# A change to a kernel

A Trainium2 kernel in Tile. Each change is traced through the code before it is run; then its result is given, and at the end why.

## The reference

~~~python
import jax, jax.numpy as jnp
from jax import lax
import numpy as np
D_MODEL = 1024
BATCH = 1
SEQ = 1024
DEPTH = 1
D_PLE = 256
HEAD_DIM = 64
ROPE_DIM = HEAD_DIM // 4
ROPE_THETA = 500000.0
N_HEADS_A = 8
N_HEADS_B = 8
WIDTH_A = N_HEADS_A * HEAD_DIM
WIDTH_B = N_HEADS_B * HEAD_DIM
N_IDX_HEADS = 8
IDX_DIM = 64
TOPK_MAX = 256
Q_BLOCK = 128
EPS = 1e-6
NEG = -1e30
SPLITS = (WIDTH_A, HEAD_DIM, HEAD_DIM, WIDTH_A,
          N_IDX_HEADS * IDX_DIM, IDX_DIM, N_IDX_HEADS,
          WIDTH_B, WIDTH_B, WIDTH_B, N_HEADS_B, WIDTH_B)
D_IN = sum(SPLITS)
kernel_name = "hybrid_dsa_fox_gated_block"
def _offsets():
    offs, acc = [], 0
    for w in SPLITS[:-1]:
        acc += w
        offs.append(acc)
    return offs
def rmsnorm(x, g):
    xf = x.astype(jnp.float32)
    y = xf * lax.rsqrt(jnp.mean(xf * xf, axis=-1, keepdims=True) + EPS) * g.astype(jnp.float32)
    return y.astype(x.dtype)
def partial_rope(x, pos):
    half = ROPE_DIM // 2
    freqs = ROPE_THETA ** (-jnp.arange(half, dtype=jnp.float32) / half)
    ang = pos.astype(jnp.float32)[:, None] * freqs[None, :]
    cos = jnp.cos(ang)[None, :, None, :]
    sin = jnp.sin(ang)[None, :, None, :]
    x1 = x[..., :half].astype(jnp.float32)
    x2 = x[..., half:ROPE_DIM].astype(jnp.float32)
    rot = jnp.concatenate([x1 * cos - x2 * sin, x2 * cos + x1 * sin], axis=-1).astype(x.dtype)
    return jnp.concatenate([rot, x[..., ROPE_DIM:]], axis=-1)
def to_blocks(t):
    B, S = t.shape[:2]
    t = t.reshape((B, S // Q_BLOCK, Q_BLOCK) + t.shape[2:])
    return jnp.moveaxis(t, 1, 0)
def from_blocks(t):
    t = jnp.moveaxis(t, 0, 1)
    return t.reshape((t.shape[0], t.shape[1] * t.shape[2]) + t.shape[3:])
def dsa_branch(qa, ka, va, qi, ki, wi):
    B, S = ka.shape[:2]
    topk = min(TOPK_MAX, S // 4)
    nb = S // Q_BLOCK
    key_pos = jnp.arange(S)
    scale = HEAD_DIM ** -0.5
    def block(args):
        blk, q_blk, qi_blk, wi_blk = args
        q_pos = blk * Q_BLOCK + jnp.arange(Q_BLOCK)
        causal = key_pos[None, :] <= q_pos[:, None]
        dots = jnp.einsum('bqhd,bsd->bqhs', qi_blk, ki)
        score = jnp.einsum('bqhs,bqh->bqs', jax.nn.relu(dots).astype(jnp.float32),
                           wi_blk.astype(jnp.float32))
        score = jnp.where(causal[None], score, -jnp.inf)
        _, sel = lax.top_k(score, topk)
        k_sel = jax.vmap(lambda k, i: k[i])(ka, sel)
        v_sel = jax.vmap(lambda v, i: v[i])(va, sel)
        logits = jnp.einsum('bqhd,bqkd->bhqk', q_blk, k_sel).astype(jnp.float32) * scale
        valid = sel <= q_pos[None, :, None]
        logits = jnp.where(valid[:, None], logits, NEG)
        probs = jax.nn.softmax(logits, axis=-1).astype(v_sel.dtype)
        return jnp.einsum('bhqk,bqkd->bqhd', probs, v_sel)
    out = lax.map(block, (jnp.arange(nb), to_blocks(qa), to_blocks(qi), to_blocks(wi)))
    return from_blocks(out)
def fox_branch(qb, kb, vb, log_f):
    B, S = qb.shape[:2]
    nb = S // Q_BLOCK
    key_pos = jnp.arange(S)
    scale = HEAD_DIM ** -0.5
    c = jnp.cumsum(log_f, axis=1)
    c_k = jnp.transpose(c, (0, 2, 1))
    def block(args):
        blk, q_blk, cq_blk = args
        q_pos = blk * Q_BLOCK + jnp.arange(Q_BLOCK)
        causal = key_pos[None, :] <= q_pos[:, None]
        logits = jnp.einsum('bqhd,bshd->bhqs', q_blk, kb).astype(jnp.float32) * scale
        logits = logits + jnp.transpose(cq_blk, (0, 2, 1))[..., None] - c_k[:, :, None, :]
        logits = jnp.where(causal[None, None], logits, NEG)
        probs = jax.nn.softmax(logits, axis=-1).astype(vb.dtype)
        return jnp.einsum('bhqs,bshd->bqhd', probs, vb)
    out = lax.map(block, (jnp.arange(nb), to_blocks(qb), to_blocks(c)))
    return from_blocks(out)
def setup_inputs(seed: int = 0) -> dict:
    key = jax.random.key(seed)
    ks = jax.random.split(key, 14)
    f32 = jnp.float32
    nrm = lambda k, shape, fan_in: jax.random.normal(k, shape, f32) * (fan_in ** -0.5)
    x = jax.random.normal(ks[0], (BATCH, SEQ, D_MODEL), f32)
    p = jax.random.normal(ks[1], (DEPTH, BATCH, SEQ, D_PLE), f32)
    w_in = nrm(ks[2], (DEPTH, D_MODEL, D_IN), D_MODEL)
    b_forget = jax.random.uniform(ks[3], (DEPTH, N_HEADS_B), f32, 1.0, 5.0)
    w_branch_a = nrm(ks[4], (DEPTH, WIDTH_A, D_MODEL), WIDTH_A)
    w_branch_b = nrm(ks[5], (DEPTH, WIDTH_B, D_MODEL), WIDTH_B)
    w_merge = nrm(ks[6], (DEPTH, D_MODEL, 2 * D_MODEL), D_MODEL)
    w_out = nrm(ks[7], (DEPTH, D_MODEL, D_MODEL), D_MODEL)
    g_pre = 1.0 + 0.02 * jax.random.normal(ks[8], (DEPTH, D_MODEL), f32)
    g_post = 1.0 + 0.02 * jax.random.normal(ks[9], (DEPTH, D_MODEL), f32)
    w_ple = nrm(ks[10], (DEPTH, D_PLE, D_MODEL), D_PLE)
    w_ple_gate = nrm(ks[11], (DEPTH, D_MODEL, D_MODEL), D_MODEL)
    g_ple = 1.0 + 0.02 * jax.random.normal(ks[12], (DEPTH, D_MODEL), f32)
    return {"x": x, "p": p, "w_in": w_in, "b_forget": b_forget,
            "w_branch_a": w_branch_a, "w_branch_b": w_branch_b, "w_merge": w_merge,
            "w_out": w_out, "g_pre": g_pre, "g_post": g_post, "w_ple": w_ple,
            "w_ple_gate": w_ple_gate, "g_ple": g_ple}
def reference(x, p, w_in, b_forget, w_branch_a, w_branch_b, w_merge, w_out,
              g_pre, g_post, w_ple, w_ple_gate, g_ple):
    B, S, _ = x.shape
    pos = jnp.arange(S)
    offs = _offsets()
    idx_scale = (N_IDX_HEADS ** -0.5) * (IDX_DIM ** -0.5)
    for i in range(DEPTH):
        h = rmsnorm(x, g_pre[i])
        proj = h @ w_in[i]
        (qa, ka, va, gate_a, qi, ki, wi, qb, kb, vb, fb, gate_b) = jnp.split(proj, offs, axis=-1)
        qa = partial_rope(qa.reshape(B, S, N_HEADS_A, HEAD_DIM), pos)
        ka = partial_rope(ka.reshape(B, S, 1, HEAD_DIM), pos).reshape(B, S, HEAD_DIM)
        qi = partial_rope(qi.reshape(B, S, N_IDX_HEADS, IDX_DIM), pos)
        ki = partial_rope(ki.reshape(B, S, 1, IDX_DIM), pos).reshape(B, S, IDX_DIM)
        wi = wi * idx_scale
        att_a = dsa_branch(qa, ka, va, qi, ki, wi).reshape(B, S, WIDTH_A)
        y_a = (att_a * jax.nn.silu(gate_a)) @ w_branch_a[i]
        log_f = jax.nn.log_sigmoid(fb.astype(jnp.float32) + b_forget[i].astype(jnp.float32))
        att_b = fox_branch(qb.reshape(B, S, N_HEADS_B, HEAD_DIM),
                           kb.reshape(B, S, N_HEADS_B, HEAD_DIM),
                           vb.reshape(B, S, N_HEADS_B, HEAD_DIM), log_f).reshape(B, S, WIDTH_B)
        y_b = (att_b * jax.nn.silu(gate_b)) @ w_branch_b[i]
        m_a, m_b = jnp.split(jax.nn.sigmoid(h @ w_merge[i]), 2, axis=-1)
        out = (m_a * y_a + m_b * y_b) @ w_out[i]
        x = x + rmsnorm(out, g_post[i])
        e = p[i] @ w_ple[i]
        gate = jax.nn.sigmoid(x @ w_ple_gate[i])
        x = x + rmsnorm(gate * e, g_ple[i])
    return x
_drawn_inputs = setup_inputs
def setup_inputs(seed=0):
    import zlib
    import numpy as np
    out = dict(_drawn_inputs(seed))
    spreads = {}
    factors = {'g_post': 14.755, 'g_ple': 20.0}
    for name, (base, spread) in spreads.items():
        noise = np.random.default_rng([zlib.crc32(name.encode()), seed]).standard_normal(out[name].shape)
        drawn = base * np.exp(spread * noise) if base else spread * noise
        out[name] = __import__('jax').numpy.asarray(drawn.astype(out[name].dtype))
    for name, factor in factors.items():
        out[name] = (out[name] * factor).astype(out[name].dtype)
    return out
~~~

## The kernel

This version passes the check below. Parts that the changes do not touch are left out, as marked.

~~~python
import heapq
import re
from contextlib import ExitStack
import numpy as np
import concourse.bass as bass
import concourse.tile as tile
from concourse import mybir
from concourse._compat import with_exitstack
from concourse.masks import make_identity
F32 = mybir.dt.float32
F32R = mybir.dt.float32r
BF16 = mybir.dt.bfloat16
I32 = mybir.dt.int32
AF = mybir.ActivationFunctionType
ALU = mybir.AluOpType
PSUM = bass.MemoryType.PSUM
DRAM = bass.MemoryType.DRAM
P = 128
S = 1024
D = 1024
NB = S // P
KC = D // P
HD = 64
TOPK = 256
EPS = 1e-6
NEG = -1e30
LOW = -1e38
C_QA, C_KA, C_GA = 0, 512, 640
C_QI, C_KI = 1152, 1664
C_QB, C_KB, C_VB, C_FB, C_GB = 1736, 2248, 2760, 3272, 3280
IDX_SCALE = (8 ** -0.5) * (64 ** -0.5)
ACT_FROM = 5
SIZE = {F32: 4, F32R: 4, I32: 4, BF16: 2}
KB_R, KB_F = 124, 74
AHEAD = 1
GRAIN = 256
class VTile:
    def __init__(self, space, shape, dtype, group, name):
        self.space, self.shape, self.dtype, self.group, self.name = space, tuple(shape), dtype, group, name
        free = shape[1:] if space != "D" else shape
        self.n = int(np.prod(free))
        self.bytes = self.n * SIZE[dtype]
        self.writer = np.full((2, self.n), -1, np.int64)
        self.readers = []
        self.left = 0
        self.off = None
        self.end = 0.0
        self.real = None
def _axes(pattern):
    return [g[1:-1].split() if g[0] == "(" else [g] for g in re.findall(r"\([^)]*\)|\S+", pattern)]
class Ref:
    def __init__(self, t, chain, rows, idx, dtype):
        self.t, self.chain, self.rows, self.idx, self.dtype = t, chain, rows, idx, dtype
    @property
    def shape(self):
        if self.t.space == "D":
            return self.idx.shape
        return (self.rows[1] - self.rows[0],) + self.idx.shape[1:]
    def _new(self, step, idx, rows=None, dtype=None):
        return Ref(self.t, self.chain + (step,), rows or self.rows, idx, dtype or self.dtype)
    def __getitem__(self, key):
        key = key if isinstance(key, tuple) else (key,)
        if self.t.space == "D":
            return self._new(("__getitem__", (key,), {}), self.idx[key])
        a, b, _ = key[0].indices(self.rows[1] - self.rows[0])
        rows = (self.rows[0] + a, self.rows[0] + b)
        return self._new(("__getitem__", (key,), {}), self.idx[(slice(None),) + key[1:]], rows)
    def bitcast(self, dt):
        return self._new(("bitcast", (dt,), {}), self.idx, dtype=dt)
    def unsqueeze(self, ax):
        return self._new(("unsqueeze", (ax,), {}), np.expand_dims(self.idx, ax))
    def broadcast_to(self, shape):
        return self._new(("broadcast_to", (shape,), {}), np.broadcast_to(self.idx, (1,) + tuple(shape[1:])))
    def partition_broadcast(self, n):
        return self._new(("partition_broadcast", (n,), {}), self.idx)
    def rearrange(self, pattern, **sizes):
        lhs, rhs = (_axes(q) for q in pattern.split("->"))
        size, shape = dict(sizes), []
        for grp, n in zip(lhs, self.idx.shape):
            known = int(np.prod([size[a] for a in grp if a in size]))
            for a in grp:
                size.setdefault(a, n // known)
            shape += [size[a] for a in grp]
        flat = [a for grp in lhs for a in grp]
        idx = self.idx.reshape(shape).transpose([flat.index(a) for grp in rhs for a in grp])
        idx = idx.reshape([int(np.prod([size[a] for a in grp])) for grp in rhs])
        return self._new(("rearrange", (pattern,), sizes), idx)
    def real(self):
        ap = self.t.real
        for name, a, k in self.chain:
            ap = getattr(ap, name)(*a, **k)
        return ap
    def cover(self):
        if self.t.space == "D":
            return (0,), np.unique(self.idx)
        halves = tuple(h for h in (0, 1) if self.rows[0] < 64 * (h + 1) and self.rows[1] > 64 * h)
        return halves, np.unique(self.idx)
class Op:
    def __init__(self, n, prio):
        self.n, self.prio = n, prio
        self.var = []
        self.deps = set()
        self.tiles = []
        self.succ = []
ENGINES = ("T", "V", "A", "G", "S")
LAT = {"T": 170.0, "V": 150.0, "A": 180.0, "G": 170.0, "S": 0.0, "D": 60.0}
DMA_FIXED, DMA_RATE = 2000.0, 300.0
SQRT_SET = 1300.0
def _cost(eng, method, a, k):
    if method == "dma_start":
        return 1000.0 if eng == "G" else 60.0
    out = k.get("out", a[0] if a else None)
    n = int(np.prod(out.shape[1:]))
    ins = [q for q in list(a[1:]) + list(k.values()) if isinstance(q, Ref)]
    if eng == "T":
        if method == "transpose":
            return 107.0 if a[1].dtype == F32 else 54.0
        rate = 4 if k["rhs"].dtype == F32 else 1
        m = k["lhsT"].shape[1]
        return max(n / 2.4 * rate, 107.0 if m > 64 else 54.0) + 1
    if eng == "A":
        c = n * 0.833 + 55
        if isinstance(k.get("bias"), Ref):
            c += 45
        if "accum_out" in k:
            c += 45
        return c
    if eng == "G":
        return 150 + n * (2.39 if len(ins) > 1 else 1.2 if method == "affine_select" else 3.57)
    psum = any(q.t.space == "P" for q in ins + [out])
    if method == "reciprocal":
        return 69 + 6.25 * n
    if method in ("tensor_copy", "tensor_scalar", "tensor_scalar_mul", "tensor_scalar_add", "tensor_scalar_min",
                  "memset") and not psum:
        return 69 + n * (1.16 if "accum_out" in k else 0.52)
    return 69 + 1.04 * n
class Program:
    def __init__(self, tc, quota):
        self.tc, self.nc = tc, tc.nc
        self.quota = quota
        self.ops, self.tiles = [], []
        self.base, self.phase, self.seq = 0, 0, 0
        self.open_group = None
        self.T, self.V, self.A, self.G, self.S = (_Eng(self, e) for e in ENGINES)
    def tile(self, shape, dtype, group, name, space=None):
        space = space or {F32R: "R"}.get(dtype, "F")
        t = VTile(space, shape, dtype, group, name)
        self.tiles.append(t)
        free = t.shape[1:] if space != "D" else t.shape
        idx = np.arange(t.n).reshape(((1,) if space != "D" else ()) + free)
        return Ref(t, (), (0, P), idx, dtype)
    def psum(self, shape, group, name, dtype=F32):
        return self.tile(shape, dtype, group, name, "P")
    def const(self, real, dtype=None):
        t = VTile("C", tuple(real.shape), dtype or F32, None, "c")
        t.real = real
        return Ref(t, (), (0, P), np.arange(t.n).reshape((1,) + t.shape[1:]), t.dtype)
    def dram(self, pool, shape, name):
        t = VTile("D", shape, F32, None, name)
        t.real = pool.tile(list(shape), F32, name=name)
        return Ref(t, (), None, np.arange(t.n).reshape(t.shape), F32)
    def _touch(self, op, ref, write):
        t = ref.t
        if t not in op.tiles:
            op.tiles.append(t)
            t.left += 1
        halves, idx = ref.cover()
        for h in halves:
            w = t.writer[h, idx]
            op.deps.update(np.unique(w).tolist())
            if write:
                keep = []
                for o, hs, ridx in t.readers:
                    if h in hs and np.intersect1d(ridx, idx, assume_unique=True).size:
                        op.deps.add(o)
                        if len(hs) == 1 and len(ridx) <= len(idx) and np.isin(ridx, idx).all():
                            continue
                    keep.append((o, hs, ridx))
# ... lines 179 to 184 left out
    def _op(self):
        op = Op(len(self.ops), self.base + self.seq)
        op.phase = self.phase
        self.seq += 1
        self.ops.append(op)
        return op
    def rec(self, calls, hold=()):
        op = self.open_group
        if op is None:
            op = self._op()
        _, method, a, k = calls[0]
        outs = [k["out"] if "out" in k else a[0]]
        if "accum_out" in k:
            outs.append(k["accum_out"])
        seen = [id(q) for q in outs]
        ins = [q for q in list(a) + list(k.values()) if isinstance(q, Ref) and id(q) not in seen]
        for q in ins:
            self._touch(op, q, False)
        for q in outs:
            if isinstance(q, Ref):
                self._touch(op, q, True)
        for t in hold:
            if t.t not in op.tiles:
                op.tiles.append(t.t)
                t.t.left += 1
        if not op.var:
            op.var = [(e, []) for e, _, _, _ in calls]
        for (e, m, a_, k_), (_, lst) in zip(calls, op.var):
            lst.append((m, a_, k_))
        if method == "dma_start":
            ref = next(q for q in (k.get("out"), k.get("in_"), *a) if isinstance(q, Ref))
            op.dma = int(np.prod(ref.shape)) * 4
        op.deps.discard(-1)
        op.deps.discard(op.n)
    def group(self):
        return _Group(self)
    def at(self, base, phase):
        self.base, self.phase = base, phase
    def any(self, *calls, hold=()):
        self.rec(list(calls), hold)
    def schedule(self):
        ops = self.ops
        for op in ops:
            op.wait = len(op.deps)
            op.cost = {e: sum(_cost(e, *c) for c in lst) for e, lst in op.var}
            op.sqrt = any(k.get("func", a[2] if len(a) > 2 else None) == AF.Sqrt for e, lst in op.var if e == "A"
                          for m, a, k in lst if m == "activation")
            op.tab = any(m == "activation" and a[2] in (AF.Exp, AF.Tanh) for e, lst in op.var if e == "A"
                         for m, a, k in lst)
            for d in op.deps:
                ops[d].succ.append(op.n)
            op.need = [t for t in op.tiles if t.space in "RFP"]
        fifo = {}
        for t in self.tiles:
            q = self.quota[t.group]
            if q[1]:
                fifo.setdefault(t.group, []).append(t)
        fifo = {g: lst[::-1] for g, lst in fifo.items()}
        mem = {"R": np.zeros(KB_R * 1024 // GRAIN), "F": np.zeros(KB_F * 1024 // GRAIN), "P": np.zeros(8)}
        unit = {"R": GRAIN, "F": GRAIN, "P": 2048}
        used = {g: 0 for g in self.quota}
        todo = {g: 0 for g in self.quota}
        where = {}
        for t in self.tiles:
            todo[t.group] += 1
            where[t.group] = t.space
        avail = {"R": KB_R * 1024, "F": KB_F * 1024, "P": 8 * 2048}
        keep = {g: q[3] * 1024 for g, q in self.quota.items() if len(q) > 3}
        begun = {g for g, q in self.quota.items() if len(q) > 4}
        left_in = {}
        for op in ops:
            if op.phase is not None:
                left_in[op.phase] = left_in.get(op.phase, 0) + 1
        phases = sorted(left_in)
        cache = {}
        free = {e: 0.0 for e in ENGINES}
        ready = {e: [] for e in ENGINES}
        dma_free, table = 0.0, None
        order = []
        def window(space, n):
            c = cache.get((space, n))
            if c is None:
                v = np.lib.stride_tricks.sliding_window_view(mem[space], n).max(axis=1)
                c = cache[space, n] = (v, v.min())
            return c
        def alloc_at(op):
            if op.phase is not None and op.phase > phases[0] + AHEAD:
                return None
            at, more, nth = 0.0, {}, {}
            for t in op.need:
                if t.off is None:
                    q, ff = self.quota[t.group][:2]
                    more[t.group] = more.get(t.group, 0) + t.bytes
                    nth[t.group] = nth.get(t.group, 0) + 1
                    if used[t.group] + more[t.group] > q * 1024 or ff and fifo[t.group][-nth[t.group]] is not t:
                        return None
                    rest = avail[t.space] - sum(n for g, n in more.items() if where[g] == t.space)
                    for g, m in keep.items():
                        if where[g] == t.space and todo[g]:
                            if g in begun and g not in more:
                                rest -= max(0, m - used[g])
                            elif g in more and g not in begun:
                                rest -= max(0, m - more[g])
                    if rest < 0:
                        return None
                    at = max(at, window(t.space, -(-t.bytes // unit[t.space]))[1])
            return at
        def make_ready(op):
            op.r = {}
            for e, _ in op.var:
                r = 0.0
                for d in op.deps:
                    o = ops[d]
                    r = max(r, o.end + (0.0 if o.eng == e and not hasattr(o, "dma") else o.lat))
                op.r[e] = r
                ready[e].append(op)
        for op in ops:
            if not op.wait:
                make_ready(op)
        while len(order) < len(ops):
            best = None
            for e in ENGINES:
                t0 = free[e]
                for op in ready[e]:
                    s = max(t0, op.r[e])
                    key = (s, op.prio)
                    if best is not None and key >= best[0]:
                        continue
                    if len(op.var) > 1:
                        fin = s + op.cost[e]
                        if any(max(free[x], op.r[x]) + op.cost[x] < fin for x in op.r if x != e):
                            continue
                    if op.need:
                        at = alloc_at(op)
                        if at is None or at == np.inf:
                            continue
                        if at > s:
                            key = (at, op.prio)
                            if best is not None and key >= best[0]:
                                continue
                    best = (key, e, op)
            if best is None:
                left = [o for o in ops if not hasattr(o, "end")]
                names = [(o.n, [t.name for t in o.tiles], [x for x, _ in o.var]) for o in left if not o.wait][:12]
                raise RuntimeError(f"no operation can run: {len(left)} left; {names}; {used}")
            (s, _), e, op = best
            for x, _ in op.var:
                ready[x].remove(op)
            c = op.cost[e]
            if e == "A" and (op.sqrt or op.tab):
                kind = "sqrt" if op.sqrt else "exp"
                if table != kind:
                    c += SQRT_SET
                    table = kind
            op.eng, op.start = e, s
            free[e] = s + c
            if hasattr(op, "dma"):
                beg = max(s + c, dma_free)
                dma_free = beg + op.dma / DMA_RATE
                op.end, op.lat = dma_free + DMA_FIXED, LAT["D"]
            else:
                op.end, op.lat = s + c, LAT[e]
            for t in op.need:
                if t.off is None:
                    n = -(-t.bytes // unit[t.space])
                    v, _ = window(t.space, n)
                    ok = np.nonzero(v <= max(s, v.min()))[0]
                    t.off = int(ok[-1] if self.quota[t.group][2] else ok[0])
                    mem[t.space][t.off:t.off + n] = np.inf
                    for q in [q for q in cache if q[0] == t.space]:
                        del cache[q]
                    used[t.group] += t.bytes
                    avail[t.space] -= n * unit[t.space]
                    todo[t.group] -= 1
                    begun.add(t.group)
                    if self.quota[t.group][1]:
                        fifo[t.group].pop()
                t.left -= 1
                t.end = max(t.end, op.end)
                if not t.left:
                    n = -(-t.bytes // unit[t.space])
                    mem[t.space][t.off:t.off + n] = t.end + 100
                    for q in [q for q in cache if q[0] == t.space]:
                        del cache[q]
                    used[t.group] -= t.bytes
                    avail[t.space] += n * unit[t.space]
            order.append(op)
            if op.phase is not None:
                left_in[op.phase] -= 1
            while phases and not left_in[phases[0]]:
                phases.pop(0)
            for d in op.succ:
                ops[d].wait -= 1
                if not ops[d].wait:
                    make_ready(ops[d])
        self.order = order
        self.length = max(o.end for o in order)
    def emit(self, arena):
        eng = {"T": self.nc.tensor, "V": self.nc.vector, "A": self.nc.scalar, "G": self.nc.gpsimd, "S": self.nc.sync}
        def real(q):
            return q.real() if isinstance(q, Ref) else q
        for op in self.order:
            for t in op.need:
                if t.real is None:
                    t.real = self.place(t, arena)
            for x, calls in op.var:
                if x == op.eng:
                    for m, a, k in calls:
                        getattr(eng[x], m)(*[real(q) for q in a], **{n: real(q) for n, q in k.items()})
    def place(self, t, arena):
        if t.space == "P":
            ap = arena["P"][:, t.off]
            words = -(-t.bytes // 4)
            ap = ap[:, :words]
        else:
            w = t.off * GRAIN // 4
            ap = arena[t.space][:, w:w + -(-t.bytes // 4)]
        if t.dtype != (F32R if t.space == "R" else F32):
            ap = ap.bitcast(t.dtype)
        free = t.shape[1:]
        if len(free) > 1:
            names = "abcd"[:len(free)]
            ap = ap.rearrange(f"p ({' '.join(names)}) -> p {' '.join(names)}", **dict(zip(names[1:], free[1:])))
        return ap
class _Group:
    def __init__(self, prog):
        self.prog = prog
    def __enter__(self):
        self.prog.open_group = self.prog._op()
    def __exit__(self, *a):
        self.prog.open_group = None
class _Eng:
    def __init__(self, prog, name):
        self._prog, self._name = prog, name
    def __getattr__(self, method):
        def call(*a, hold=(), **k):
            self._prog.rec([(self._name, method, a, k)], hold)
        return call
QUOTA = {
# ... lines 424 to 431 left out
    "xr": (8, 1, 0, 4), "uA": (6, 1, 0, 2), "sgA": (4, 1, 0, 2),
    "s": (6, 1, 0, 2), "t": (4, 1, 0, 2, 1), "o": (4, 1, 0, 2), "d": (6, 0, 0, 2, 1), "is": (6, 1, 0, 2, 1), "pe": (6, 1, 0, 2),
    "et": (4, 1, 0, 2),
}
STEP = 100000
@with_exitstack
def hybrid_block_kernel(ctx: ExitStack, tc: tile.TileContext, x, p, w_in, b_forget, w_branch_a,
# ... lines 439 to 441 left out
    cp = ctx.enter_context(tc.tile_pool(name="cp", bufs=1))
    pp = ctx.enter_context(tc.tile_pool(name="pp", bufs=1, space=PSUM))
    dr = ctx.enter_context(tc.tile_pool(name="dr", bufs=1, space=DRAM))
    pg = Program(tc, QUOTA)
    V, A, G, T, SY = pg.V, pg.A, pg.G, pg.T, pg.S
    def f(ap):
        return ap.bitcast(F32)
    def bc(ap, n):
        return ap.unsqueeze(len(ap.shape)).broadcast_to(tuple(ap.shape) + (n,))
    ident_ = cp.tile([P, P], F32, name="ident")
    make_identity(nc, ident_)
    ident = pg.const(ident_)
    def ctile(shape, dtype, name):
        return pg.const(cp.tile([P] + list(shape), dtype, name=name), dtype)
# ... lines 456 to 460 left out
    G.memset(tri0, 0.0)
    G.affine_select(out=tri0, in_=tri0, compare_op=ALU.is_ge, fill=NEG, base=P,
                    pattern=[[-1, 2 * P]], channel_multiplier=1)
    trib = ctile([P], BF16, "trib")
    V.tensor_copy(trib, tri0[:, P:])
    triu = ctile([P], F32, "triu")
    G.memset(triu, 1.0)
    G.affine_select(out=triu, in_=triu, compare_op=ALU.is_ge, fill=0.0, base=0,
                    pattern=[[1, P]], channel_multiplier=-1)
    rankw = ctile([640], BF16, "rankw")
# ... lines 471 to 478 left out
    def small(n):
        if n_st[0] + n > 512:
            n_st[0] = 0
        n_st[0] += n
        return stats[:, n_st[0] - n:n_st[0]]
    def cast(out_, in_, hold=()):
        pg.any(("A", "copy", (out_, in_), {}), ("V", "tensor_copy", (out_, in_), {}), hold=hold)
    def split_w(src, hi, lo):
        pg.any(("A", "copy", (hi, src), {}), ("V", "tensor_copy", (hi, src), {}))
        pg.any(("G", "tensor_sub", (lo, src, f(hi)), {}), ("V", "tensor_sub", (lo, src, f(hi)), {}))
    def split_p(src, hi, lo):
        cast(hi, src)
        V.tensor_sub(lo, src, f(hi))
    def load_wT(src, nk, name, grp="W"):
        ws = []
        sr = src.rearrange("(k p) c -> p k c", p=P)
        for k in range(0, nk, 4):
            w = pg.tile([P, 2, 4, P], F32R, grp, f"{name}_{k}")
            st = pg.tile([P, 4, P], F32, "st", f"{name}_s{k}")
            SY.dma_start(st, sr[:, k:k + 4, :], hold=[w])
            split_w(st, w[:, 0], w[:, 1])
            ws += [(w[:, 0, q], w[:, 1, q]) for q in range(4)]
        return ws
    def mm3(ps, lh, ll, rh, rl, first, last, hold=()):
        with pg.group():
            T.matmul(ps, lhsT=lh, rhs=rh, start=first, stop=False, hold=hold)
            T.matmul(ps, lhsT=lh, rhs=rl, start=False, stop=False)
            T.matmul(ps, lhsT=ll, rhs=rh, start=False, stop=last)
    hh = [[pg.tile([P, 4, 512], F32R, "hT", f"hh{t}{g}") for g in range(2)] for t in range(2)]
    hl = [[pg.tile([P, 4, 512], F32R, "hT", f"hl{t}{g}") for g in range(2)] for t in range(2)]
    def projT(w, t, name, hold=()):
        ps = pg.psum([P, 512], "d", name)
        for k in range(KC):
            mm3(ps, *w[k], hh[t][k // 4][:, k % 4], hl[t][k // 4][:, k % 4],
                k == 0, k == KC - 1, hold if k == 0 else ())
        return ps
    score = [None, None] + [pg.tile([P, (i + 1) * P], F32, "sc", f"score{i}") for i in range(2, NB)]
# ... lines 516 to 523 left out
    gb = pg.tile([P, D], F32, "gb", "gb")
# ... lines 525 to 527 left out
    def load_x(b):
        xt[b] = pg.tile([P, D], F32, "x", f"x{b}")
        SY.dma_start(xt[b], x[0, b * P:(b + 1) * P, :])
# ... lines 531 to 533 left out
    w2 = pg.tile([P, 2, KC, 208], F32R, "w2", "w2")
    for k in range(0, KC, 2):
        st = pg.tile([P, 2, 208], F32, "st", f"w2s{k}")
# ... lines 537 to 540 left out
    def load_wn(c0, name):
        ws = []
        for k in range(0, KC, 2):
            w = pg.tile([P, 2, 2, 256], F32R, "wn", f"{name}{k}")
            st = pg.tile([P, 2, 256], F32, "st", f"{name}s{k}")
            SY.dma_start(st, wv[:, k:k + 2, c0:c0 + 256], hold=[w])
            split_w(st, w[:, 0], w[:, 1])
            ws += [(w[:, 0, 0], w[:, 1, 0]), (w[:, 0, 1], w[:, 1, 1])]
        return ws
    jx = pg.tile([P, D], BF16, "jk", "jx")
    for b in range(NB):
# ... lines 552 to 554 left out
        ss, sd = small(1), small(1)
        A.activation(jx, xb, AF.Square, accum_out=ss)
        A.activation(sd, ss, AF.Sqrt, scale=1.0 / D, bias=eps_t)
        V.reciprocal(ss, sd)
        V.scalar_tensor_tensor(xb, xb, ss, gb, op0=ALU.mult, op1=ALU.mult)
# ... lines 560 to 566 left out
    kdi = pg.tile([P, S], F32R, "ki", "kdi")
    kli = pg.tile([P, S], F32R, "ki", "kli")
    wi = ctile([NB, 8], F32, "wi")
    fb = ctile([NB, 8], F32, "fb")
    def rope_split(nat, H, b, hl_t, name):
        csb = cs[:, b, :]
        t1 = pg.tile([P, 2, H, 16], F32, "rt", name + "t1")
        t1, t2 = t1[:, 0], t1[:, 1]
        def cb(c0, c1):
            return csb[:, c0:c1].unsqueeze(1).broadcast_to((P, H, c1 - c0))
# ... lines 577 to 579 left out
        V.tensor_add(nat[:, :, 0:16], t1, t2)
        if hl_t is not None:
            cast(hl_t[:, :, 0:HD], nat)
            pg.any(("G", "tensor_sub", (hl_t[:, :, HD:P], nat, f(hl_t[:, :, 0:HD])), {}),
                   ("V", "tensor_sub", (hl_t[:, :, HD:P], nat, f(hl_t[:, :, 0:HD])), {}))
    def k_split(nat, name):
        kt = pg.tile([P, 2, 2, HD], F32R, "kt", name)
        src = nat.unsqueeze(1).broadcast_to((P, 2, HD))
        V.tensor_copy(kt[:, 0], src)
        V.tensor_sub(kt[:, 1], src, f(kt[:, 0]))
        return kt
    def nat_proj(ps, w, b):
        t, c = b // 4, slice((b % 4) * P, (b % 4 + 1) * P)
        for k in range(KC):
            wh, wl = w(k)
            mm3(ps, hh[t][k // 4][:, k % 4, c], hl[t][k // 4][:, k % 4, c], wh, wl, k == 0, k == KC - 1)
    def q_stack(ps, b, name, scale):
        nat = pg.tile([P, 4, HD], F32, "nat", f"{name}n")
        A.activation(nat, ps.rearrange("p (h d) -> p h d", d=HD), AF.Copy, scale=scale)
        hlt = pg.tile([P, 4, P], F32R, "hlt", f"{name}hl")
        rope_split(nat, 4, b, hlt, name)
        qs = pg.tile([P, 4, P], F32R, "qs", f"{name}qs")
        pt = pg.psum([P, 4, P], "t", f"{name}t", F32R)
        with pg.group():
            for h in range(4):
                T.transpose(pt[:, h], hlt[:, h], identr)
        cast(qs, f(pt))
        return qs
    def p2_block(b):
# ... lines 609 to 611 left out
        nk = pg.tile([P, 208], F32, "nk", f"nk{b}")
        A.copy(nk, ps2[:, :208])
        V.tensor_scalar_mul(wi[:, b], nk[:, 192:200], IDX_SCALE)
        V.tensor_copy(fb[:, b], nk[:, 200:208])
        vt = pg.tile([P, P], F32R, "kt", f"vt{b}")
# ... lines 617 to 624 left out
        with pg.group():
            for n, kt in enumerate((kti, kta)):
                for m in range(2):
                    T.transpose(pt[:, 2 * n + m], kt[:, m].rearrange("p a d -> p (a d)"), identr)
        A.copy(kdi[:, bs], f(pt[:, 0]))
        A.copy(kli[:, bs], f(pt[:, 1]))
        ka_t = pg.tile([P, 2, P], F32R, "kt", f"ka_t{b}")
        A.copy(ka_t, f(pt[:, 2:4]))
        for m in range(2):
            SY.dma_start(kda_d[m][:, bs], f(ka_t[:, m]))
    def score_block(b, g, wqi):
# ... lines 636 to 642 left out
        for h in range(4):
            for c in range(nch):
                ks = slice(c * w, (c + 1) * w)
                s = pg.psum([P, 512], "is", f"is{b}_{g}{h}_{c}")
                with pg.group():
                    T.matmul(s[:, :w], lhsT=qs[:, h], rhs=kdi[:, ks], start=True, stop=False)
                    T.matmul(s[:, :w], lhsT=qs[:, h], rhs=kli[:, ks], start=False, stop=True)
                r = pg.tile([P, 512], F32, "rl", f"rl{b}_{g}{h}_{c}")
                A.activation(r[:, :w], s[:, :w], AF.Relu)
                wi_ = wi[:, b, 4 * g + h:4 * g + h + 1]
                if g == 0 and h == 0:
                    V.tensor_scalar_mul(sc[:, ks], r[:, :w], wi_)
                else:
                    V.scalar_tensor_tensor(sc[:, ks], r[:, :w], wi_, sc[:, ks], op0=ALU.mult, op1=ALU.add)
        if g:
            G.affine_select(out=sc[:, b * P:], in_=sc[:, b * P:], compare_op=ALU.is_ge, fill=LOW,
                            base=0, pattern=[[-1, P]], channel_multiplier=1)
    for b in range(NB):
# ... lines 661 to 665 left out
    FB = (P, NB, 8)
    lf = pg.tile([P, 6, NB, 8], F32, "fg", "lf")
# ... lines 668 to 670 left out
    A.activation(u, u, AF.Exp, scale=-1.0)
# ... lines 672 to 678 left out
    V.scalar_tensor_tensor(s_, s_, 1.0, w_, op0=ALU.add, op1=ALU.mult)
# ... lines 680 to 684 left out
    ones = pg.tile([P, P], F32, "fg", "ones")
# ... lines 686 to 688 left out
    T.matmul(pcv, lhsT=triu, rhs=z.rearrange("p a b -> p (a b)"), start=True, stop=False)
    T.matmul(pcv, lhsT=ones, rhs=ex.rearrange("p a b -> p (a b)"), start=False, stop=True)
    V.tensor_scalar_mul(negc.rearrange("p a b -> p (a b)"), pcv, -1.0)
    ncr = pg.tile([P, S], F32, "fg", "ncr")
    for t in range(2):
        pt = pg.psum([P, 4, P], "t", f"nct{t}")
        for b in range(4):
            T.transpose(pt[:8, b], negc[:, 4 * t + b, :], ident)
        A.copy(ncr[:8, t * 512:(t + 1) * 512], pt[:8].rearrange("p a b -> p (a b)"))
    SY.dma_start(negc_d, ncr[:8])
    def chunks(n):
        if n <= 512:
            return [(0, n)]
        w = (n // 2 + P - 1) // P * P
        return [(0, w), (w, n)]
    def logits(qs, kd, ql, kl, n, in1, diag, rsum, name):
        chs = chunks(n)
        nch = len(chs)
        mx = small(2)
        parts = []
        for c, (k0, k1) in enumerate(chs):
            w = k1 - k0
            s = pg.psum([P, 512], "s", f"{name}s{c}")
            dg = diag and k1 == n
            with pg.group():
                T.matmul(s[:, :w], lhsT=qs, rhs=kd[:, k0:k1], start=True, stop=False)
                T.matmul(s[:, :w], lhsT=ql, rhs=kl[:, k0:k1], start=False, stop=not dg)
                if dg:
                    T.matmul(s[:, w - P:w], lhsT=identb, rhs=trib, start=False, stop=True)
            d = pg.tile([P, w], F32, "P", f"{name}P{c}")
            V.tensor_tensor_reduce(out=d, in0=s[:, :w], in1=in1[:, k0:k1], scale=-1.0,
                                   scalar=-LOW if c == 0 else mx[:, 0:1], op0=ALU.add, op1=ALU.min,
                                   accum_out=mx[:, c:c + 1])
            parts.append((k0, d))
        rs = small(2) if nch == 2 else None
# ... lines 724 to 729 left out
    def pblk(parts, j):
        k0, d = [q for q in parts if q[0] <= j * P][-1]
        return d[:, j * P - k0:(j + 1) * P - k0]
    def pv(rows, nbs, vs, name):
        o = pg.psum([P, 4, P], "o", name + "o")
        jmax = max(nbs)
        for j in range(jmax):
# ... lines 737 to 741 left out
            pw = pg.tile([P, 2, 4, P], F32R, "pt", f"{name}h{j}")
# ... lines 743 to 747 left out
    def silu2(sg, ps):
        A.activation(sg, ps, AF.Tanh, scale=0.5)
        V.scalar_tensor_tensor(sg, sg, 1.0, ps, op0=ALU.add, op1=ALU.mult)
    def pair_b(pr):
        wk = load_wT(w_in[0, :, C_KB + pr * P:C_KB + (pr + 1) * P], KC, f"wkb{pr}")
        kd = [pg.tile([P, S], F32R, "B", f"kd{pr}_{h}") for h in range(2)]
        kl = pg.tile([P, S], F32R, "B", f"kl{pr}")
# ... lines 755 to 764 left out
        qs = [pg.tile([P, S], F32R, "B", f"qb{pr}_{h}") for h in range(2)]
# ... lines 766 to 776 left out
        for t in range(2):
            vT = pg.tile([P, 512], F32, "vT", f"vT{pr}{t}")
            vst = pg.tile([P, 4, 2, P], F32R, "B", f"vs{pr}{t}")
# ... lines 780 to 790 left out
        for t in range(2):
            g_ = pg.tile([P, 512], F32, "sg", f"sg{pr}{t}")
# ... lines 793 to 796 left out
        for h in range(2):
            ncb.append(pg.tile([P, S], F32, "ncb", f"ncb{pr}{h}"))
            SY.dma_start(ncb[h], negc_d[2 * pr + h].partition_broadcast(P), hold=kd)
        for t in range(2):
            u_ = pg.tile([P, 512], F32, "u", f"u{pr}_{t}")
            rin = small(8).rearrange("p (h b) -> p h b", h=2)
            for h in range(2):
# ... lines 804 to 813 left out
                s_t = pg.tile([P, 512], F32, "s_", f"s_{hd}_{t}")
# ... lines 815 to 817 left out
            rb = pg.tile([P, 4, 2, HD], F32, "rb", f"rbx{pr}_{t}")
# ... lines 819 to 825 left out
            ah = pg.tile([P, 2, 512], F32R, "ah", f"ah{pr}_{t}")
# ... lines 827 to 829 left out
    def top_k():
        NQ = NB - 2
# ... lines 832 to 837 left out
        cnt, thr_c, mn, need = (ctile([NQ], F32, n) for n in ("cnt", "thr_c", "mn", "need"))
        jv = pg.tile([P, S], BF16, "jk", "jv")
        ja = pg.tile([P, S], BF16, "jk", "ja")
        SH = (P, NQ)
        def cb_(b):
            return bits[:, b:b + 1].broadcast_to(SH)
        def count(op, fast):
            for i in range(NB - 1, 1, -1):
                n = (i + 1) * P
                c1 = cnt[:, i - 2:i - 1]
                t1 = f(cnd)[:, i - 2:i - 1]
                if fast and i >= ACT_FROM:
                    A.activation(ja[:, :n], score[i], AF.Sign, bias=t1, accum_out=c1)
                else:
                    V.tensor_scalar(jv[:, :n], score[i], scalar1=t1, scalar2=None, op0=op, op1=ALU.add, accum_out=c1)
# ... lines 853 to 857 left out
        V.tensor_scalar(add, cnt, scalar1=0.0, scalar2=-1.0, op0=ALU.is_lt, op1=ALU.mult)
        V.tensor_tensor(out=xo, in0=add, in1=cb_(31), op=ALU.bitwise_or)
        V.tensor_tensor(out=add, in0=add, in1=cb_(32), op=ALU.bitwise_xor)
        V.tensor_tensor(out=cur, in0=add, in1=cb_(31), op=ALU.bitwise_and)
        V.tensor_copy(xa, xo)
        na = ACT_FROM - 2
        V.tensor_tensor(out=xa[:, na:], in0=xo[:, na:], in1=bits[:, 31:32].broadcast_to((P, NQ - na)),
                        op=ALU.bitwise_xor)
# ... lines 866 to 872 left out
        V.tensor_tensor(out=cnd, in0=cur, in1=xo, op=ALU.bitwise_xor)
        G.memset(mn, 0.0)
        G.memset(cnt, 0.0)
        for i in range(ACT_FROM, NB):
# ... lines 877 to 880 left out
            for c, (k0, k1) in enumerate(chunks(n)):
                j = pg.tile([P, k1 - k0], F32, "eq", f"jm{i}_{c}")
# ... lines 883 to 887 left out
        V.tensor_scalar(add, cnt, scalar1=TOPK - 0.5, scalar2=-1.0, op0=ALU.is_gt, op1=ALU.mult)
        V.tensor_tensor(out=cur, in0=mn.bitcast(I32), in1=add, op=ALU.bitwise_and)
        V.tensor_tensor(out=add, in0=add, in1=cb_(32), op=ALU.bitwise_xor)
        V.tensor_tensor(out=cnd, in0=cnd, in1=add, op=ALU.bitwise_and)
        V.tensor_tensor(out=cnd, in0=cnd, in1=cur, op=ALU.bitwise_or)
        count(ALU.is_gt, False)
        V.tensor_scalar(need, cnt, scalar1=-1.0, scalar2=float(TOPK), op0=ALU.mult, op1=ALU.add)
        thr = f(cnd)
        for i in range(2, NB):
            n = (i + 1) * P
            t1 = thr[:, i - 2:i - 1]
            eq = pg.tile([P, n], BF16, "eq", f"eq{i}")
            V.tensor_scalar(eq, score[i], scalar1=t1, scalar2=None, op0=ALU.is_equal)
            eqT = pg.tile([P, i + 1, P], BF16, "eqT", f"eqT{i}")
# ... lines 902 to 920 left out
    def q_a():
        for g in range(2):
            wqa = load_wn(C_QA + g * 256, f"wqa{g}")
            for b in range(NB):
                psq = pg.psum([P, 256], "d", f"pa_{b}{g}")
                nat_proj(psq, lambda k: wqa[k], b)
                SY.dma_start(qsa_d[b][g], f(q_stack(psq, b, f"qa{b}{g}", 0.125)))
    def gates_a():
        for g in range(4):
            wg = load_wT(w_in[0, :, C_GA + g * P:C_GA + (g + 1) * P], KC, f"wga{g}")
            for t in range(2):
                sgt = pg.tile([P, 512], F32, "t4", f"sga{g}_{t}")
                ps = projT(wg, t, f"pga{g}_{t}", [sgt])
                silu2(sgt, ps)
                SY.dma_start(sga_d[g][:, t * 512:t * 512 + 512], sgt)
    def merge_gates():
        for g in range(16):
            mi, j = 1 - g // 8, g % 8
            c0 = mi * D + j * P
            wm = load_wT(w_merge[0, :, c0:c0 + P], KC, f"wm{mi}_{j}")
            for t in range(2):
                th = pg.tile([P, 512], F32, "t4", f"th{mi}_{j}_{t}")
                ps = projT(wm, t, f"pm{mi}_{j}_{t}", [th])
                A.activation(th, ps, AF.Tanh, scale=0.5)
                SY.dma_start(th_d[mi][j][:, t * 512:t * 512 + 512], th)
    at = {}
    def mixer_a():
        kda = pg.tile([P, S], F32R, "kva", "kda")
        kla = pg.tile([P, S], F32R, "kva", "kla")
        G.dma_start(kda, kda_d[0])
        G.dma_start(kla, kda_d[1])
        vsa = pg.tile([P, NB, P], F32R, "kva", "vsa")
        G.dma_start(vsa, va_d)
        for i in range(NB):
# ... lines 955 to 958 left out
            if i % 4 == 0:
                for g in range(4):
                    for e in range(2):
                        at[0, g, e, t] = pg.tile([P, 512], F32R, "att", f"at0{g}{e}{t}")
            qs = []
            for g in range(2):
                q = pg.tile([P, 4, P], F32R, "qsa", f"qA{i}{g}")
                G.dma_start(q, qsa_d[i][g])
                qs.append(q)
            sgb = pg.tile([P, 4, P], F32, "sgA", f"sgA{i}")
# ... lines 969 to 971 left out
            uu = pg.tile([P, 2, 2 * P], F32, "uA", f"uA{i}")
            rin = small(8).rearrange("p (g r) -> p g r", g=2)
            for g in range(2):
# ... lines 975 to 980 left out
                s_t = pg.tile([P, 2 * P], F32, "s_", f"sA{i}_{g}")
# ... lines 982 to 986 left out
            rb = pg.tile([P, 4, 2, HD], F32, "rb", f"rbA{i}")
# ... lines 988 to 1012 left out
    mt = [[[pg.tile([P, 4, 512], F32R, "m", f"m{t}{e}{g}") for g in range(2)] for e in range(2)] for t in range(2)]
    for t in range(2):
        pg.at(6 * STEP, 7 + t)
        c = slice(t * 512, t * 512 + 512)
        for g in range(4):
            for e in range(2):
                at[1, g, e, t] = pg.tile([P, 512], F32R, "att", f"at1{g}{e}{t}")
                G.dma_start(at[1, g, e, t], att_d[e][g][t])
        for j in range(8):
# ... lines 1022 to 1024 left out
            for mi in range(2):
                th = pg.tile([P, 512], F32, "th", f"thl{mi}_{j}_{t}")
# ... lines 1027 to 1036 left out
    QW = 256
    def load_q(src, q, name):
        ws = []
        sv = src.rearrange("(k p) c -> p k c", p=P)
        for k in range(0, KC, 2):
            w = pg.tile([P, 2, 2, QW], F32R, "wo", f"{name}{k}")
            st = pg.tile([P, 2, QW], F32, "st", f"{name}s{k}")
            SY.dma_start(st, sv[:, k:k + 2, q * QW:(q + 1) * QW], hold=[w])
            split_w(st, w[:, 0], w[:, 1])
            ws += [(w[:, 0, 0], w[:, 1, 0]), (w[:, 0, 1], w[:, 1, 1])]
        return ws
    x1 = [pg.tile([P, D], F32, "x1", f"x1{b}") for b in range(NB)]
    ge = [pg.tile([P, D], F32, "ge", f"ge{b}") for b in range(NB)]
    s1 = ctile([NB, 8], F32, "s1")
    s2 = ctile([NB, 8], F32, "s2")
    xT = [[[pg.tile([P, 4, 512], F32R, "xT", f"xT{t}{e}{g}") for g in range(2)] for e in range(2)] for t in range(2)]
    gpb = pg.tile([P, D], F32, "g", "gpb")
    SY.dma_start(gpb, g_post[0].partition_broadcast(P))
    jo = pg.tile([P, QW], BF16, "jk", "jo")
    pg.at(6 * STEP, 9)
    for q in range(4):
        wo = load_q(w_out[0], q, f"wo{q}")
        for b in range(NB):
# ... lines 1060 to 1069 left out
            xb = pg.tile([P, D], F32, "xr", f"xr{b}")
# ... lines 1071 to 1083 left out
    pT = [pg.tile([P, 2, 2, 512], F32R, "pT", f"pT{t}") for t in range(2)]
    for b in range(NB):
        pb = pg.tile([P, 256], F32, "pb", f"pb{b}")
# ... lines 1087 to 1093 left out
    glb = pg.tile([P, D], F32, "g", "glb")
    SY.dma_start(glb, g_ple[0].partition_broadcast(P))
    for q in range(4):
        wg = load_q(w_ple_gate[0], q, f"wg{q}")
        cq = slice(q * QW, (q + 1) * QW)
        we = pg.tile([P, 2, 2, QW], F32R, "we", f"we{q}")
        st = pg.tile([P, 2, QW], F32, "st", f"wes{q}")
# ... lines 1101 to 1125 left out
    arena = {
        "R": cp.tile([P, KB_R * 256], F32R, name="arena_r"),
        "F": cp.tile([P, KB_F * 256], F32, name="arena_f"),
        "P": pp.tile([P, 8, 512], F32, name="arena_p"),
# ... lines 1130 to 1132 left out
_INS = ["x", "p", "w_in", "b_forget", "w_branch_a", "w_branch_b", "w_merge", "w_out", "g_pre", "g_post",
        "w_ple", "w_ple_gate", "g_ple"]
_OUTS = [((1, S, D), "float32")]
def _rope_table():
    import numpy as np
    freqs = (500000.0 ** (-np.arange(8) / 8.0)).astype(np.float32)
    ang = (np.arange(S, dtype=np.float32)[:, None] * freqs[None, :]).astype(np.float64)
    c, s = np.cos(ang).astype(np.float32), np.sin(ang).astype(np.float32)
    return np.ascontiguousarray(np.concatenate([c, c, -s, s], axis=1))
def kernel(**inputs):
# ... lines 1143 to 1148 left out
    for name, a in named:
        arrays[f"in_{name}_dram"] = a
        args.append(nc.dram_tensor(f"in_{name}_dram", a.shape, mybir.dt.from_np(a.dtype), kind="ExternalInput").ap())
    for i, (shape, dtype) in enumerate(_OUTS):
        dt = mybir.dt.from_np(_np.dtype(dtype))
        args.append(nc.dram_tensor(f"out_{i}_dram", shape, dt, kind="ExternalOutput").ap())
# ... lines 1155 to 1159 left out
~~~

## The check

Each version is built for the chip and then run in the instruction-level simulator with its race detector on. The run must end, and the outputs must be finite and agree with the reference within bounds. A version can fail by a data race, a semaphore race, a deadlock, NaN or inf, wrong values, a read of memory that it has not written, or a refusal by the build. The simulator fills memory that was never written with NaN and refuses most reads of bytes that still belong to an earlier tile. Tile gives a tile its slot at its first write; tiles of one tag take their slots in the order in which the code first writes them, while other ready work may be reordered; a deadlock over slots is found when the kernel is built. The race detector takes semaphore waits and drains, with what follows from them, as order. Queue order serves between TensorE's matmuls and transposes, except in the row-tile case below; on another engine it does not order a compute instruction's write after an earlier compute instruction's read, whatever the distance. It also counts as data races, when nothing orders them, two engines on one PSUM bank and 32-partition quadrant, reads included; two matmuls from different row tiles of one tiling mode into one bank and quadrant; and two Pool instructions in which different Q7 cores both read or both write the same 16 partitions, the cores being counted from each operand's start partition. A wait on an engine's compute instruction covers its earlier compute instructions. Most reads of SBUF or PSUM bytes last written under another tensor's name are refused, padding included.

## Change 1, to the kernel above

~~~diff
--- before.py
+++ after.py
@@ -103,12 +103,14 @@
         self.tiles = []
         self.succ = []
 ENGINES = ("T", "V", "A", "G", "S")
-LAT = {"T": 170.0, "V": 150.0, "A": 180.0, "G": 170.0, "S": 0.0, "D": 60.0}
-DMA_FIXED, DMA_RATE = 2000.0, 300.0
+LAT = {"TT": 0, "TV": 197, "TA": 197, "TG": 200, "VV": 127, "VA": 140, "VT": 205, "VG": 155, "AV": 143, "AA": 34, "AT": 200,
+       "AG": 160, "GG": 124, "GV": 95, "GA": 130, "GT": 150, "TS": 100, "VS": 100, "AS": 100, "GS": 100}
+MORE_WAITS = 93.0
+DMA_START, DMA_END, DMA_RATE = 1125.0, 900.0, 360.0
 SQRT_SET = 1300.0
 def _cost(eng, method, a, k):
     if method == "dma_start":
-        return 1000.0 if eng == "G" else 60.0
+        return 1000.0 if eng == "G" else 475.0
     out = k.get("out", a[0] if a else None)
     n = int(np.prod(out.shape[1:]))
     ins = [q for q in list(a[1:]) + list(k.values()) if isinstance(q, Ref)]
@@ -121,19 +123,24 @@
     if eng == "A":
         c = n * 0.833 + 55
         if isinstance(k.get("bias"), Ref):
-            c += 45
+            c += 110
         if "accum_out" in k:
-            c += 45
+            c += 95
         return c
     if eng == "G":
-        return 150 + n * (2.39 if len(ins) > 1 else 1.2 if method == "affine_select" else 3.57)
+        if method == "memset":
+            return 40 + 0.8 * n
+        return 100 + n * (2.2 if len(ins) > 1 else 1.2 if method == "affine_select" else 3.57)
+    ptr = 60.0 if any(isinstance(q, Ref) and q.shape[1:] == (1,) for q in [k.get("scalar1"), *a[2:3]]) else 0.0
     psum = any(q.t.space == "P" for q in ins + [out])
     if method == "reciprocal":
         return 69 + 6.25 * n
     if method in ("tensor_copy", "tensor_scalar", "tensor_scalar_mul", "tensor_scalar_add", "tensor_scalar_min",
                   "memset") and not psum:
-        return 69 + n * (1.16 if "accum_out" in k else 0.52)
-    return 69 + 1.04 * n
+        return 69 + ptr + n * (1.05 if "accum_out" in k else 0.52)
+    if method == "tensor_tensor_reduce":
+        return 85 + 1.04 * n
+    return 69 + ptr + 1.04 * n
 class Program:
     def __init__(self, tc, quota):
         self.tc, self.nc = tc, tc.nc
@@ -259,6 +266,7 @@
         cache = {}
         free = {e: 0.0 for e in ENGINES}
         ready = {e: [] for e in ENGINES}
+        known = {e: {} for e in ENGINES}
         dma_free, table = 0.0, None
         order = []
         def window(space, n):
@@ -288,6 +296,17 @@
                     if rest < 0:
                         return None
                     at = max(at, window(t.space, -(-t.bytes // unit[t.space]))[1])
+            if at < np.inf and sum(nth.values()) > 1:
+                trial = {}
+                for t in op.need:
+                    if t.off is None:
+                        m = trial.setdefault(t.space, mem[t.space].copy())
+                        n = -(-t.bytes // unit[t.space])
+                        v = np.lib.stride_tricks.sliding_window_view(m, n).max(axis=1)
+                        at = max(at, v.min())
+                        ok = np.nonzero(v <= at)[0]
+                        o = int(ok[-1] if self.quota[t.group][2] else ok[0])
+                        m[o:o + n] = np.inf
             return at
         def make_ready(op):
             op.r = {}
@@ -295,7 +314,7 @@
                 r = 0.0
                 for d in op.deps:
                     o = ops[d]
-                    r = max(r, o.end + (0.0 if o.eng == e and not hasattr(o, "dma") else o.lat))
+                    r = max(r, o.end + (0.0 if hasattr(o, "dma") else LAT[o.eng + e]))
                 op.r[e] = r
                 ready[e].append(op)
         for op in ops:
@@ -336,19 +355,35 @@
                 if table != kind:
                     c += SQRT_SET
                     table = kind
+            need = {}
+            for d in op.deps:
+                o = ops[d]
+                key = "D" if hasattr(o, "dma") else o.eng
+                if key != "T" or e != "T":
+                    need[key] = max(need.get(key, -1), o.pos)
+            fresh = [x for x, n in need.items() if n > known[e].get(x, -1)]
+            c += MORE_WAITS * max(0, len(fresh) - 1)
+            for d in op.deps:
+                for x, n in ops[d].clock.items():
+                    known[e][x] = max(known[e].get(x, -1), n)
+            op.pos = len(order)
+            op.clock = dict(known[e])
+            op.clock["D" if hasattr(op, "dma") else e] = op.pos
+            if e == "T":
+                known["T"]["T"] = op.pos
             op.eng, op.start = e, s
             free[e] = s + c
             if hasattr(op, "dma"):
-                beg = max(s + c, dma_free)
-                dma_free = beg + op.dma / DMA_RATE
-                op.end, op.lat = dma_free + DMA_FIXED, LAT["D"]
+                dma_free = max(s + DMA_START, dma_free) + op.dma / DMA_RATE
+                op.end = dma_free + DMA_END
             else:
-                op.end, op.lat = s + c, LAT[e]
+                op.end = s + c
             for t in op.need:
                 if t.off is None:
                     n = -(-t.bytes // unit[t.space])
-                    v, _ = window(t.space, n)
-                    ok = np.nonzero(v <= max(s, v.min()))[0]
+                    v, least = window(t.space, n)
+                    assert least < np.inf
+                    ok = np.nonzero(v <= max(s, least))[0]
                     t.off = int(ok[-1] if self.quota[t.group][2] else ok[0])
                     mem[t.space][t.off:t.off + n] = np.inf
                     for q in [q for q in cache if q[0] == t.space]:
~~~

### Trace

1. Hunks in the diff's order.
 - `LAT` becomes a table keyed by producer and consumer engine; `MORE_WAITS`, `DMA_START`, `DMA_END` arrive and `DMA_FIXED` goes. A queued S DMA costs 475 instead of 60.
 - `_cost` gets new constants for A, G and V, with a `ptr` term.
 - `schedule` gains `known`.
 - `alloc_at` gains a trial placement on copies of `mem` in spaces R, F and P.
 - `make_ready` uses `LAT[o.eng + e]`.
 - The commit part adds `need`, `fresh`, `op.pos`, `op.clock`, and new DMA end times.
 - Placement gains `assert least < np.inf`.
 - No emitted operand, shape, flag or buffer name is edited. The emission order, the engine picked for an `any`, and the arena offsets may change.

2. Can the new table raise a KeyError? `ENGINES` is T, V, A, G, S. From T: TT, TV, TA, TG, TS. From V: VV, VA, VT, VG, VS. From A: AV, AA, AT, AG, AS. From G: GG, GV, GA, GT, GS. That is 20 keys, every non-S producer with every consumer. An S producer would need "ST" and similar, but the printed S calls are all `SY.dma_start`, and `rec` gives those `op.dma`, so `0.0 if hasattr(o, "dma")` is taken before the lookup. A G DMA takes the same branch. Closed for the printed calls.

3. Are there users of the removed names? `op.lat` was read only in `make_ready`, whose line is replaced; `DMA_FIXED` only in the commit part, also replaced. The last `LAT[e]` becomes `op.end = s + c`. Closed.

4. `_cost` with real operands. For the `V.tensor_scalar_mul(sc[:, ks], r[:, :w], wi_)` call, `a[2:3]` holds `wi_`; `wi[:, b, 4*g+h:4*g+h+1]` has idx (1, 1), so `shape[1:]` is (1,) and ptr is 60. For the `count` call `k.get("scalar1")` is a Ref `t1` with shape (128, 1). For `V.memset` or a float scalar, `isinstance` is false. For a two-argument call `a[2:3]` is empty. `G.memset(mn, 0.0)` returns early with n = 6. `tensor_tensor_reduce` has `out` in `k`, n = w. Every path returns a number.

5. The clock bookkeeping, first trips. A first op has no deps: `need` empty, `fresh` empty, max(0, -1) = 0, `op.pos` = 0, `op.clock` set. A later op reads `o.pos` and `ops[d].clock` for each dep; a dep is always committed, because an op becomes ready only when `wait` reaches 0 through `op.succ`. Key "D" covers both DMA queues, and `known[e].get(x, -1)` tolerates it. The names `key`, `x`, `n` are rebound after `(s, _), e, op = best`; `key` is rebuilt on the next trip, `n` is set again in the tile loop, and `e` and `op` are not rebound. The extra cost lands in `c` before `free[e] = s + c`. Closed.

6. Can a changed order break data? Emission follows `self.order`, which remains topological over `op.deps`. `_touch` adds the last writers for every access and the readers for a write (its tail is left out). The `stats` ring from `small`, the constants and the DRAM tiles go through that same tracking. Multi-matmul pieces such as `mm3` are one op through `pg.group()`, so nothing lands between their three matmuls. Any order the scheduler picks therefore keeps the recorded order per element.

7. Can a changed offset alias live bytes? On placement `mem[t.space][t.off:t.off + n] = np.inf`; it becomes `t.end + 100` only when `t.left` is 0, meaning every op touching that tile has been committed. A later occupant is emitted after all of them, and real accesses go through views of the arena tiles, so the semaphores between old readers and a new writer come from access tracking on those tiles, not from simulated times. A wrong latency estimate cannot remove a wait. A PSUM tile takes one whole 2048-byte unit, hence one bank, so a `start=True` cannot clear another live tile's bits; the Trainium skill's PSUM page says that clearing spans the whole bank. Closed.

8. Could two accumulations inside one PSUM tile interleave under a new order? `projT` and `nat_proj` accumulate on one region, where each `mm3` reads after or rewrites the previous one's elements, so writer deps chain them. The body of `pv` is left out in part, so its flags are not judged. The TensorE key TT is 0, as it was before for same-engine deps, so T order is pulled mainly by operand readiness and `prio`.

9. The trial in `alloc_at`. It runs only with at least two unplaced tiles. Example: `SY.dma_start(st, ..., hold=[w])` places `st` in F and `w` in R: two separate copies, and each least matches the plain window, so the result is unchanged. `projT` with `hold=[sgt]` touches P and F, again separate. For two tiles in one space, the first is marked inf in the copy and the second must find a window; if none exists, `v.min()` is inf, `at` is inf, and the caller skips the op. Formerly such an op could be placed over live bytes, as `v <= inf` holds everywhere. The copy is never stored back to `mem`.

10. Can the assert fire although the trial succeeded? The trial picks the first tile with `v <= at`, while the commit picks with `max(s, least)`, and s can exceed `at`. A larger threshold may choose a different hole for the first tile and split the run wanted by the second. That needs two new tiles in one space in one op and a nearly full arena. The printed multi-tile ops chiefly pair different spaces; the `ncb` load with `hold=kd` pairs an F tile with R tiles of 4096 bytes each, equal sizes, where a hole that serves one serves the other unless it is misaligned. Possible in form, not shown to occur. For single-tile ops `at` is already `v.min()` and finite, so the assert holds.

11. Can the new order reach "no operation can run"? Of what availability depends on, `quota`, `fifo`, `keep` and `phase` are not altered. `keep` reserves bytes for groups that are in `begun`, or that this op starts, and still have tiles to place, and `AHEAD` limits phases. Trial refusals can only wait for other ops to free space. Part of `QUOTA` is left out, so a greedy dead end under the new timings cannot be excluded by count, yet no printed line leads to one.

12. Engine choice: `any` alternatives are copies between A and V, and SBUF subtractions between G and V, as in `split_w` where `st`, `hi` and `lo` are in F and R. None gives G a PSUM operand, which the Trainium skill's PSUM page forbids. Closed.

13. Weighing: the emitted instructions are the same, and their order and addresses stay protected by the deps and by access tracking. The riskiest new access is a second tile placed in one op; the trial's `m[o:o + n] = np.inf` and the skip on inf close most of it, leaving a small chance of the assert or of an allocation dead end at build time. The forecast is a pass, with a build refusal as the runner-up.

Verdict before the run: it passes the check (chance of passing: 82 in 100).

### Result

The version passed the check.

## Why change 1 passed

A near version gave wrong values:

~~~text
output 0 (1, 1024, 1024): relative error 4.721e-01 (under 2e-2 is asked for); farthest at (0, 438, 473): -14.697638511657715 for -141.2254180908203
~~~

From that version to this one:

~~~diff
--- before.py
+++ after.py
@@ -297,4 +297,15 @@
                         return None
                     at = max(at, window(t.space, -(-t.bytes // unit[t.space]))[1])
+            if at < np.inf and sum(nth.values()) > 1:
+                trial = {}
+                for t in op.need:
+                    if t.off is None:
+                        m = trial.setdefault(t.space, mem[t.space].copy())
+                        n = -(-t.bytes // unit[t.space])
+                        v = np.lib.stride_tricks.sliding_window_view(m, n).max(axis=1)
+                        at = max(at, v.min())
+                        ok = np.nonzero(v <= at)[0]
+                        o = int(ok[-1] if self.quota[t.group][2] else ok[0])
+                        m[o:o + n] = np.inf
             return at
         def make_ready(op):
@@ -371,6 +382,7 @@
                 if t.off is None:
                     n = -(-t.bytes // unit[t.space])
-                    v, _ = window(t.space, n)
-                    ok = np.nonzero(v <= max(s, v.min()))[0]
+                    v, least = window(t.space, n)
+                    assert least < np.inf
+                    ok = np.nonzero(v <= max(s, least))[0]
                     t.off = int(ok[-1] if self.quota[t.group][2] else ok[0])
                     mem[t.space][t.off:t.off + n] = np.inf
~~~

The riskiest place is an operation that places several new tiles in one space. The old loop in `alloc_at` asked `window(...)` for each tile against the same `mem`, so two tiles could both count on one hole. At commit the first tile sets `mem` to `np.inf` there. If no window is left, `v.min()` is inf, `v <= max(s, v.min())` holds everywhere, and the second tile lands on live bytes, by `ok[0]` or `ok[-1]`.

The trial stops this: `m[o:o + n] = np.inf` takes the first place in the copy before the second is sought, `at` then becomes inf, and the caller skips the operation. `assert least < np.inf` refuses to commit such a placement.

The near version lacked both and gave relative error 4.721e-01, which fits overwritten live data. The message names no tile; a likely operation is the `ncb` load with `hold=kd`, which can place two R tiles. Tiles of one space are views of one large arena tile, so access tracking orders the overlap instead of refusing it, and the run ends with finite wrong numbers.

The kernel before the change had the same loose line. Its older timing likely never led to that state; no run shows the occupancy. The deciding rule, that live granules carry inf, comes from the code.

On a chip. No chip run of this version is shown, and a pass in the simulator leaves that open.

The trace in hindsight. The forecast was right. Step 9 decided it: an inf in the trial copy makes the caller skip the operation, and the old test "holds everywhere". Step 7's "Closed" needs step 9, since marking live bytes inf did not by itself keep the old commit off them. Step 13's "the emitted instructions are the same" is false: `best` picks the engine of each `any` by the changed costs, as step 1 itself allows. The count of 20 latency keys is right. The pass settles the open doubts of steps 10 and 11 for this schedule: neither the assert nor "no operation can run" fired. Steps 6 and 8 rest partly on left-out lines of `_touch` and `pv`, and step 11 on left-out quotas.

To carry over. When a change moves the timing of a scheduler that places buffers itself, check that an operation placing several buffers in one space reserves each before seeking the next, and that a full arena cannot satisfy the placement test through inf.
